# A change to a kernel

A Trainium2 kernel in raw Bass. Each change is traced through the code before it is run; then its result is given, and at the end why.

## The inputs

From the reference program:

~~~python
D_MODEL = 1024
BATCH = 1
SEQ = 512
DEPTH = 2
GRID_W = 64
CTX_LEN = 256
N_MIXERS = 2
N_A_LAYERS = (DEPTH + 1) // 2
N_B_LAYERS = DEPTH // 2
CHUNK = 64
EPS = 1e-6
N_MOD = 6
A_HEADS = 8
A_DK = D_MODEL // 16
A_DV = D_MODEL // 8
A_PROJ = 2 * A_HEADS * A_DK + 2 * A_HEADS * A_DV + 4 * A_HEADS
CONV_W = 5
B_HEADS = 8
B_DK = D_MODEL // B_HEADS
B_DV = D_MODEL // B_HEADS
B_PROJ = 2 * B_HEADS * B_DK + 2 * B_HEADS * B_DV
ROPE_BASE = 10000.0
N_EXPERTS = 16
EXPERT_FF = D_MODEL
CAPACITY_FACTOR = 2
DEPTH_2 = 1
MIX_WIDTH = D_MODEL
DA_HEADS = 4
DA_QK_DIM = 64
DA_V_DIM = 2 * DA_QK_DIM
DA_WIDTH = DA_HEADS * DA_V_DIM
GLA_HEADS = 4
GLA_V_DIM = 64
GLA_K_DIM = GLA_V_DIM // 2
GLA_WIDTH = GLA_HEADS * GLA_V_DIM
GLA_GATE_RANK = 16
GLA_GATE_NORM = 16.0
GLA_CHUNK = 64
POOL_WINDOWS = (2, 4, 8, 16)
POOL_GROUPS = 4
POOL_WIDTH = MIX_WIDTH - DA_WIDTH - GLA_WIDTH
POOL_GROUP_DIM = POOL_WIDTH // POOL_GROUPS
DA_Q_COLS = DA_HEADS * 2 * DA_QK_DIM
DA_V_COLS = DA_WIDTH
def setup_inputs(seed=0):
    out = dict(first_inputs(seed))
    for name, value in second_inputs(seed + 1).items():
        if name != "x":
            out[name + "_2"] = value
    return out
def setup_inputs(seed=0):
    import zlib
    import numpy as np
    out = dict(_drawn_inputs(seed))
    spreads = {}
    factors = {'norm_mix_g': 4.553,
     'norm_ffn_g': 4.888,
     'mlstm_conv_b': 8.0,
     'mlstm_igate_b': 8.0,
     'mlstm_head_norm_g': 5.833,
     'ret_group_norm_g': 8.0,
     'lambda_vecs_2': 5.166,
     'gla_gate_b_2': 5.596}
    for name, (base, spread) in spreads.items():
        noise = np.random.default_rng([zlib.crc32(name.encode()), seed]).standard_normal(out[name].shape)
        drawn = base * np.exp(spread * noise) if base else spread * noise
        out[name] = jnp.asarray(drawn.astype(out[name].dtype))
    for name, factor in factors.items():
        out[name] = (out[name] * factor).astype(out[name].dtype)
    return out
~~~

## The kernel

This version passes the check below. Parts that the changes do not touch are left out, as marked.

~~~python
from contextlib import ExitStack
import numpy as np
import concourse.bass as bass
from concourse import mybir
F32 = mybir.dt.float32
U32 = mybir.dt.uint32
ACT = mybir.ActivationFunctionType
ALU = mybir.AluOpType
AX_X = mybir.AxisListType.X
P = 128
D = 1024
KT = D // P
LAT, CTX = 512, 256
TOK = LAT + CTX
LT, CT = LAT // P, CTX // P
TT = LT + CT
# ... lines 17 to 19 left out
HEADS = 8
A_DK, DV = 64, 128
CONV_W = 5
EXPERTS = 16
# ... lines 24 to 27 left out
GLA_HEADS, GLA_DK, GLA_DV, GLA_RANK, GLA_CHUNK = 4, 32, 64, 16, 64
# ... lines 29 to 43 left out
BOTH = ((0, LAT), (LAT, TOK))
LATENT = ((0, LAT),)
class Signals:
    AT_ONCE = 70
    over = []
    def __init__(self, nc, stage):
        self.nc, self.stage, self.by_name = nc, stage, {}
    def __getitem__(self, name):
        if name not in self.by_name:
            self.by_name[name] = self.nc.alloc_semaphore(f"{self.stage}_{name}")
        return self.by_name[name]
    def release(self):
        Signals.over.extend(self.by_name.values())
        if len(Signals.over) >= Signals.AT_ONCE:
            Signals.clear(self.nc)
    @staticmethod
    def clear(nc):
        nc.clear_and_free_semaphores(list(Signals.over))
        Signals.over.clear()
        nc.all_engine_barrier()
class Steps:
    def __init__(self, eng, sem, at=0):
        self.eng, self.sem, self.at = eng, sem, at
# ... lines 67 to 72 left out
        sb = lambda n, s: ctx.enter_context(nc.sbuf_tensor(n, s, F32))
        self.x = sb("x_feat", [P, KT, TOK])
        self.h = sb("h_feat", [P, KT, TOK])
        self.sumsq = sb("sumsq", [P, TOK])
# ... lines 77 to 87 left out
def square_sums(ctx, nc, K, name, parts, ready, sq=None, pairs=False):
    if sq is None:
        sq = ctx.enter_context(nc.sbuf_tensor(f"{name}_sq", [P, 2, TOK], F32))
    def squares(act, sig, c=None):
        if pairs:
            which = [u for u in ((2 * c - 2, 2 * c - 1) if c < len(parts) // 2 - 1 else range(2 * c - 2, 2 * c + 2)) if u >= 0]
        else:
            which = range(len(parts))
        for u in which:
            k, a, b = parts[u]
            ready(act, sig, u)
            if u >= 2:
                act.wait_ge(sig["sq_summed"], u - 1)
            act.activation(sq[:, u % 2, a:b], K.x[:, k, a:b], ACT.Square).then_inc(sig["sq_squared"], 1)
    def sums(pool, sig):
        step = Steps(pool, sig["sq_summed"])
# ... lines 104 to 110 left out
class Feed:
    SLOTS = 4
    def __init__(self, nc, ctx, name, layers):
        self.layers = layers
        self.first = [0]
# ... lines 116 to 118 left out
        self.slots = ctx.enter_context(nc.sbuf_tensor(f"{name}_slots", [P, self.SLOTS, words], F32))
        self.sig = Signals(nc, name)
        self.landed = [self.sig[f"landed_{s}"] for s in range(self.SLOTS)]
# ... lines 122 to 131 left out
    def fill(self, sp, free, limit=None):
# ... lines 133 to 144 left out
    def release(self):
        self.sig.release()
class Modulations:
    def __init__(self, nc, ctx, K, dram, sig, name, parts):
        sb = lambda n, s: ctx.enter_context(nc.sbuf_tensor(f"{name}_{n}", s, F32))
        pb = lambda n, s: ctx.enter_context(nc.psum_tensor(f"{name}_{n}", s, F32))
        self.K, self.dram, self.sig, self.parts = K, dram, sig, parts
        self.w = sb("ada_w", [P, KT, D])
        self.row = sb("ada_row", [P, D // 4])
        self.ps, self.ps_t = pb("ada_ps", [P, 512]), pb("ada_pst", [P, 512])
    def load(self, eng, first=0, end=None):
        for n in range(first, len(self.parts) if end is None else end):
            layer, part = self.parts[n]
            if n >= 1:
                eng.wait_ge(self.sig["ada_product"], n)
            eng.dma_start(self.w[:], self.dram["ada_w"][layer, part]).then_inc(self.sig["ada_landed"], 16)
    def products(self, pe, n):
        sig = self.sig
# ... lines 163 to 174 left out
    def evacuate(self, dve, n):
        dve.wait_ge(self.sig["ada_product"], n + 1)
        dve.tensor_copy(self.row[:], self.ps[:, 0:D // 4]).then_inc(self.sig["ada_row"], 1)
        self.finish(dve, n)
    def finish(self, dve, n):
        sig, K = self.sig, self.K
# ... lines 181 to 184 left out
        bias = K.vec[:, at:at + KT, 0].rearrange("p (c b) -> p c b", b=2)
# ... lines 186 to 197 left out
class SideModulations(Modulations):
    PIECES = 4
    def __init__(self, nc, ctx, K, dram, sig, name, parts, room=None):
        sb = lambda n, s: ctx.enter_context(nc.sbuf_tensor(f"{name}_{n}", s, F32))
        self.K, self.dram, self.sig, self.parts = K, dram, sig, parts
# ... lines 203 to 205 left out
        self.ps, self.ps_t = bank[:, 0:256], bank[:, 256:512]
    def load(self, eng, m):
        if m >= 1:
            eng.wait_ge(self.sig["ada_piece"], m)
        layer, part = self.parts[m // self.PIECES]
        p = m % self.PIECES
        eng.dma_start(self.w[:], self.dram["ada_w"][layer, part][:, 2 * p:2 * p + 2]).then_inc(self.sig["ada_landed"], 16)
    def piece(self, pe, m):
        sig = self.sig
# ... lines 215 to 224 left out
    def turn(self, pe, n):
# ... lines 226 to 229 left out
    def keep_row(self, dve, n):
        dve.wait_ge(self.sig["ada_piece"], self.PIECES * (n + 1))
        dve.tensor_copy(self.row[:], self.ps).then_inc(self.sig["ada_row"], 1)
def first_stage(nc, K, dram, prefetch):
    sig = Signals(nc, "first")
    with ExitStack() as ctx:
        mods = Modulations(nc, ctx, K, dram, sig, "mod0", [(0, 0), (0, 1)])
        squares, sums = square_sums(ctx, nc, K, "first", [(k, 0, TOK) for k in range(KT)],
                                    lambda eng, sig, u: eng.wait_ge(sig["x"], 16), K.h[:, 0:2])
        with nc.Block() as block:
# ... lines 240 to 266 left out
            def _(dve):
                dve.memset(K.cond[:], 0.0).then_inc(sig["cleared"], 1)
                dve.wait_ge(sig["vec"], 16)
# ... lines 270 to 276 stand in the diff
    sig = Signals(nc, name)
    tile_done, psum_free = sig["tile_done"], sig["psum_free"]
    beside = beside or {}
    def other(eng, which, when):
# ... lines 281 to 286 stand in the diff
            @block.sync
            def _(sp):
                other(sp, "sync", 0)
                feed.fill(sp, 0, limit)
                for c in range(chunks):
# ... lines 292 to 297 stand in the diff
                other(pool, "gpsimd", 1)
            @block.tensor
            def _(pe):
                other(pe, "tensor", 0)
                for c in range(chunks):
                    feed.wait(pe, c)
                    ring = feed.slot(c)
                    for m in range(per_chunk):
# ... lines 306 to 308 left out
                        if by_token:
                            for k in range(kt):
                                mm = pe.matmul(ps[:, t % 2, 0:cols], rhs[:, k, m * P:(m + 1) * P], ring[:, k],
                                               start=(k == 0), stop=(k == kt - 1))
                        else:
                            for a, b in segments:
                                for k in range(kt):
# ... lines 316 to 321 stand in the diff
                for c in range(chunks):
                    for m in range(per_chunk):
                        t = c * per_chunk + m
                        eng.wait_ge(tile_done, t + 1)
                        if by_token:
# ... lines 327 to 332 stand in the diff
                @block.scalar
                def _(act):
                    other(act, "scalar", 0)
# ... lines 336 to 343 left out
def seven(nc, K, dram, name, feed, rhs, sums, evacuate, make=True, by_token=False, mods=(), room=None, on_scalar=None,
# ... lines 345 to 347 left out
    half, hk = rhs.shape[2] // 2, kt // 2
# ... lines 349 to 352 left out
    N = width if by_token else half
    sig = Signals(nc, name)
    beside = beside or {}
# ... lines 356 to 361 left out
    def arrived(eng, g):
        for c in ((2 * g, 2 * g + 1) if pair else (g,)):
            feed.wait(eng, c)
# ... lines 365 to 370 left out
    with ExitStack() as ctx:
        S = ctx.enter_context(nc.sbuf_tensor(f"{name}_s", [P, 2, 3, hk, width], F32))
        keep = ctx.enter_context(nc.sbuf_tensor(f"{name}_keep", [P, 4, N], F32))
        first, fifth, U, V = (keep[:, n] for n in range(4))
        ps = ctx.enter_context(nc.psum_tensor(f"{name}_ps", [P, 7, 512], F32))
# ... lines 376 to 528 left out
    for room, n, half in rooms:
# ... lines 530 to 535 left out
    def first(act, n, a, b, psum):
        return act.activation(out[:, n, a:b], psum, ACT.Silu)
# ... lines 538 to 549 left out
def norm_stage(nc, K, name, out, segments, gain, shift, prefetch=None, again=False):
    T = segments[-1][1]
    sig = Signals(nc, name)
    with ExitStack() as ctx:
        rstd = ctx.enter_context(nc.sbuf_tensor(f"{name}_rstd", [P, TOK], F32))
        ps = ctx.enter_context(nc.psum_tensor(f"{name}_ps", [P, 1024], F32))
# ... lines 556 to 593 left out
def modulated_norm(nc, K, name, layer, part, segments, prefetch=None):
# ... lines 595 to 598 left out
    squares, sums = square_sums(ctx, nc, K, name, [(k, 0, width) for k in range(KT)],
                                lambda eng, sig, u: eng.wait_ge(sig["c12" if u % 2 == 0 else "c21"], u // 2 + 1), pairs=True)
# ... lines 601 to 612 left out
def log_sigmoid_on_vector(dve, steps, sig, key, z, y, s, t, out, scale=1.0):
# ... lines 614 to 626 left out
def log_sigmoid_on_scalar(act, sig, key, y):
    act.wait_ge(sig[key + "_abs"], 1)
    act.activation(y, y, ACT.Exp, scale=-1.0).then_inc(sig[key + "_exp"], 1)
def route(nc, K, dram, layer, nt, streams, router, router_landed, ids):
    name = f"route{layer}"
    T = nt * P
    sig = Signals(nc, name)
    with ExitStack() as ctx:
        sb = lambda n, s, t=F32: ctx.enter_context(nc.sbuf_tensor(f"{name}_{n}", s, t))
        logits_t = sb("logits_t", [EXPERTS, T])
        aff = sb("aff", [P, nt, EXPERTS])
        top, total = sb("top", [P, nt]), sb("total", [P, nt])
# ... lines 639 to 644 left out
        zero = sb("zero", [P, D])
# ... lines 646 to 746 left out
                dve.tensor_copy(ids["gates"][:, :, :, 0], turned[:, 3:5])
    sig.release()
def experts_stage(nc, K, dram, layer, segments):
# ... lines 750 to 766 left out
    with ExitStack() as ctx:
        sb = lambda n, s, t=F32: ctx.enter_context(nc.sbuf_tensor(f"{name}_{n}", s, t))
        rows_id = sb("rows_id", [P, 3, EXPERTS], U32)
        gates = sb("gates", [P, 2, EXPERTS, 1])
        SLOTS = 12
        ring = sb("ring", [P, SLOTS, 2, D])
        sig = Signals(nc, name)
        landed = [sig[f"w_landed_{s}"] for s in range(SLOTS)]
# ... lines 775 to 783 left out
        with ExitStack() as sub:
# ... lines 785 to 836 left out
            with nc.Block() as block:
# ... lines 838 to 900 left out
                def _(act):
# ... lines 902 to 907 left out
                    def gate(e):
                        act.wait_ge(sig["w_used"], used_up(e, GATE))
                        if e >= 1:
                            act.wait_ge(sig["hid"], e)
                        act.activation(silu_l[:], ps_lat[GATE][:], ACT.Silu).then_inc(sig["silu"], 1)
                        if both:
                            act.activation(silu_c[:], ps_ctx[GATE], ACT.Silu).then_inc(sig["silu"], 1)
# ... lines 915 to 947 left out
        sig = Signals(nc, f"{name}_sum")
        with ExitStack() as sub:
            acc_tok = sub.enter_context(nc.sbuf_tensor(f"{name}_acc", [P, nt, D], F32))
            ps = sub.enter_context(nc.psum_tensor(f"{name}_acc_ps", [P, 8, 512], F32))
            units = [(r, dt) for r in range(len(streams)) for dt in range(KT)]
            squares, sums = square_sums(sub, nc, K, f"{name}_sum", [(dt, streams[r][0] * P, streams[r][1] * P) for r, dt in units],
                                        lambda eng, sig, u: eng.wait_ge(sig["summed"], u + 1))
# ... lines 955 to 981 left out
        sig.release()
ORDER = ([4, 5, 0, 1, 2, 3], [5, 4, 3, 2, 1, 0])
def in_sequence(t, d, seg):
    rows = slice(32 * d, 32 * d + HEADS)
# ... lines 986 to 996 stand in the diff
    by_tile = lambda t: t.rearrange("p (t i) -> p t i", t=TT)
    def logits(pe, sig):
        pe.wait_ge(landed, 16)
        for a, b in BOTH:
# ... lines 1001 to 1004 left out
        mm.then_inc(sig["logits"], 1)
    def turn(pe, sig):
        pe.wait_ge(sig["m_exp"], 1)
        for n, u, rows in ((0, 0, gate_rows[:, 0]), (0, 1, gate_rows[:, 2]), (1, 0, weights[:, 1])):
            for tt in range(TT):
# ... lines 1010 to 1027 stand in the diff
                rows = slice(32 * d, 32 * d + HEADS)
                at = 32 * (2 * kind + d)
                for seg, (a, b) in enumerate(BOTH):
                    step(dve.tensor_scalar(in_sequence(t, d, seg), ps[at:at + HEADS, a:b], K.col(bias)[rows], None, ALU.add))
        log_sigmoid_on_vector(dve, step, sig, "f", fg[:], ya[:], yb[:], yc[:], lf[:])
        F, g, G = ya, yb, yc
        step(dve.tensor_tensor_scan(F[:], lf[:], zero[:], 0.0, ALU.add, ALU.add))
        step(dve.tensor_tensor(g[:], ig[:], F[:], ALU.subtract))
        step(dve.tensor_tensor_scan(G[:], g[:], g[:], 0.0, ALU.max, ALU.max))
        step(dve.tensor_tensor(F[:], F[:], G[:], ALU.add))
        for d in range(2):
            rows = slice(32 * d, 32 * d + HEADS)
            for seg, (a, b) in enumerate(BOTH):
                step(dve.tensor_copy(gate_rows[rows, 0, a:b], in_sequence(g, d, seg)))
                step(dve.tensor_scalar(gate_rows[rows, 1, a:b], in_sequence(G, d, seg), -1.0, None, ALU.mult))
                step(dve.tensor_scalar(gate_rows[rows, 2, a:b], in_sequence(F, d, seg), -1.0, None, ALU.mult))
        for d in range(2):
            rows = slice(32 * d, 32 * d + HEADS)
            end = by_tile(gate_rows[rows, 1])[:, :, 0 if d else P - 1]
            for before, tile in zip(ORDER[d], ORDER[d][1:]):
                step(dve.tensor_copy(top_in[rows, tile:tile + 1], end[:, before:before + 1]))
            step(dve.tensor_tensor(by_tile(weights[rows, 1]), by_tile(gate_rows[rows, 0]),
                                   end.unsqueeze(2).to_broadcast([HEADS, TT, P]), ALU.add))
            step(dve.tensor_tensor(decay[rows], end, top_in[rows], ALU.subtract))
        step(dve.tensor_tensor(by_tile(weights[:, 0]), by_tile(gate_rows[:, 1]),
                               top_in[:].unsqueeze(2).to_broadcast([R, TT, P]), ALU.subtract))
        dve.sem_inc(sig["rows"], 1)
        dve.memset(v[:, :, :, DV], 1.0)
    def keep_turned(dve, sig):
        dve.wait_ge(sig["turned"], 1)
        dve.tensor_copy(gate_tok[:, 0:2 * TT], turned[0])
        dve.tensor_copy(gate_tok[:, 2 * TT:3 * TT], turned[1])
    def store(pool, sig):
        pool.wait_ge(sig["m_exp"], 1)
        for d in range(2):
            rows, to = slice(32 * d, 32 * d + HEADS), slice(d * HEADS, (d + 1) * HEADS)
            pool.dma_start(dram["top_scratch"][to], gate_rows[rows, 1]).then_inc(sig["stored"], 16)
# ... lines 1065 to 1091 stand in the diff
        half = lambda h: slice(A_DK * (h % 2), A_DK * (h % 2 + 1))
# ... lines 1093 to 1130 stand in the diff
            def _(pe):
                def fill(what):
                    if turn_of[what]:
# ... lines 1134 to 1145 left out
                def turn_y(h):
                    pe.wait_ge(sig["scaled"], h + 1)
                    fill(f"y{h}")
                    for t in range(TT):
                        mm = pe.transpose(ps_s[:, tile(t)], y[:, h, t], K.ident[:])
                    mm.then_inc(sig["filled"], 1)
                def update(p, s):
                    n = STEPS * p + s
                    if s == 0:
                        pe.wait_ge(sig["k_tok"], p + 1)
                    if n >= 2:
                        pe.wait_ge(sig["state"], n - 1)
                    for d in range(2):
                        t = ORDER[d][s]
                        for i in range(2):
                            mm = pe.matmul(ps_u[half(i), n % 2, d * W1:(d + 1) * W1], k_tok[d][:, t, i], v[:, t, 2 * p + i],
                                           start=True, stop=True)
                    mm.then_inc(sig["update"], 1)
                def outs(h, q):
# ... lines 1165 to 1174 left out
                    if q == 0:
                        pe.wait_ge(sig["q_scaled"], p + 1)
                        pe.wait_ge(sig["state"], STEPS * (p + 1))
                    for b in range(2):
                        t = 2 * q + b
                        for d in range(2):
                            if place[d][t]:
                                mm = pe.matmul(out(n)[:, b, d], W[p % 2][half(h), d, tile(t)],
                                               state[half(h), p % 2, d, place[d][t] - 1], start=False, stop=True,
                                               skip_group_check=True)
                    mm.then_inc(sig["outs"], 1)
                turn_k(0)
                scores(0)
# ... lines 1188 to 1255 stand in the diff
                    for d in range(2):
                        e = E[:, h % 4, d]
                        ins = dve.scalar_tensor_tensor(e, ps_s[:, 0:TOK], A_DK ** -0.5, e, ALU.mult, ALU.mult)
                    ins.then_inc(sig["prob"], 1)
                    dve.wait_ge(sig["prob"], h + 1)
                    dve.sem_inc(sig["used"], 1)
                def scale_k(p):
                    dve.wait_ge(sig["filled"], turn_of[f"k{p}"] + 1)
                    if p >= 1:
                        dve.wait_ge(sig["update"], STEPS * p)
# ... lines 1266 to 1272 left out
                def scale_q(p):
                    dve.wait_ge(sig[f"w_{p % 2}"], 64 * (p // 2 + 1))
                    for d in range(2):
                        ins = dve.scalar_tensor_tensor(W[p % 2][:, d], W[p % 2][:, d], A_DK ** -0.5, qk[:, p], ALU.mult, ALU.mult)
                    ins.then_inc(sig["q_scaled"], 1)
                def grow(p, s):
                    n = STEPS * p + s
                    dve.wait_ge(sig["update"], n + 1)
                    if s == 0 and p >= 2:
                        dve.wait_ge(sig["outs"], unit(2 * p - 2, 0))
                    if s:
                        dve.wait_ge(sig["state"], n)
                    for d in range(2):
                        u = ps_u[:, n % 2, d * W1:(d + 1) * W1]
                        new = state[:, p % 2, d, s]
                        if s == 0:
                            ins = dve.tensor_copy(new, u)
                        else:
                            t = ORDER[d][s]
                            ins = dve.scalar_tensor_tensor(new, state[:, p % 2, d, s - 1], decay[:, PAIRS * d + p, t:t + 1], u,
                                                           ALU.mult, ALU.add)
                    ins.then_inc(sig["state"], 1)
# ... lines 1295 to 1302 left out
                def second(h, q):
                    n = unit(h, q)
                    dve.wait_ge(sig["r"], n + 1)
                    dve.wait_ge(sig["first"], n + 1)
# ... lines 1307 to 1310 left out
                def scale_y(h):
                    if h % 2 == 0:
                        dve.wait_ge(sig["root"], h // 2 + 1)
                        dve.reciprocal(ss[:, h:h + 2], ss[:, h:h + 2]).then_inc(sig["inverted"], 1)
                    dve.wait_ge(sig["inverted"], h // 2 + 1)
                    dve.tensor_tensor(y[:, h], y[:, h], ss[:, h].unsqueeze(2).to_broadcast([P, TT, DV]),
                                      ALU.mult).then_inc(sig["scaled"], 1)
                def gate(h):
# ... lines 1319 to 1362 stand in the diff
        sb = lambda n, s: ctx.enter_context(nc.sbuf_tensor(n, s, F32))
        gate_room = sb("gate_rows", [P, 3, TOK])
        gate_rows = gate_room[0:32 + HEADS]
        gate_tok = sb("gate_tok", [P, 3 * TT, 32 + HEADS])
        qk_room = sb("qk", [P, KT, TOK + 6])
        qk = qk_room[:, :, 0:TOK]
# ... lines 1369 to 1386 stand in the diff
            conv = early.enter_context(nc.sbuf_tensor("conv", [P, 2, WIDE], F32))
            ROUNDS = KT // 2
            def clear(dve, sig):
                for at in (0, 2 + LAT, CTX_AT + CTX):
                    ins = dve.memset(qk[:, :, at:at + 2], 0.0)
                ins.then_inc(sig["padded"], 1)
            def evacuate(dve, step, n, a, b, psum, extra):
# ... lines 1394 to 1433 left out
            seven(nc, K, dram, "qk", feed, K.h, halves, evacuate, mods=[(0, 2), (0, 3)], after=convolve_now,
                  beside={"scalar": silu, "vector": clear})
            def evacuate_v(dve, step, tt, c, psum, extra):
                by_head = lambda t: None if t is None else t.rearrange("p (h c) -> p h c", h=2)
# ... lines 1438 to 1452 stand in the diff
    def scalar(act, sig):
        for u in range(n + 1):
            if u < n:
                if u >= S:
                    act.wait_ge(sig["cn_summed"], u - S + 1)
                act.activation(sq[:, u % S], units[u][0], ACT.Square).then_inc(sig["cn_squared"], 1)
            if u >= 1:
                act.wait_ge(sig["cn_summed"], u)
                if u > R:
                    act.wait_ge(sig["cn_scaled"], u - R)
                act.activation(rstd[:, (u - 1) % R], ps[:, (u - 1) % 2], ACT.Sqrt, bias=K.col("eps"),
                               scale=1.0 / count).then_inc(sig["cn_root"], 1)
    def tensor(pe, sig):
        for u in range(n):
# ... lines 1467 to 1469 left out
            pe.matmul(ps[:, u % 2], ones, sq[:, u % S], start=True, stop=True).then_inc(sig["cn_summed"], 1)
    def vector(dve, sig):
        step = Steps(dve, sig["cn_dve"])
# ... lines 1473 to 1480 left out
def column_norm(nc, K, name, units, ones, count):
    sig = Signals(nc, name)
    with ExitStack() as ctx:
        sq = ctx.enter_context(nc.sbuf_tensor(f"{name}_sq", [P, 2, LAT], F32))
        rstd = ctx.enter_context(nc.sbuf_tensor(f"{name}_rstd", [P, 2, LAT], F32))
        ps = ctx.enter_context(nc.psum_tensor(f"{name}_ps", [P, 2, 512], F32))
# ... lines 1487 to 1492 left out
class Rope:
    def __init__(self, nc, ctx, dram, v):
        sb = lambda n, s: ctx.enter_context(nc.sbuf_tensor(f"rope_{n}", s, F32))
        self.dram = dram
# ... lines 1497 to 1504 left out
    def turn(self, dve, sig, x, u):
        step = Steps(dve, sig["rope"], 3 * u)
# ... lines 1507 to 1541 left out
def retention_layer(nc, K, dram):
    SCALE = DV ** -0.5
    NL, NC = 7 * P, 5 * P
    with ExitStack() as ctx:
        sb = lambda n, s: ctx.enter_context(nc.sbuf_tensor(f"ret_{n}", s, F32))
        feed = Feed(nc, ctx, "feed_r", [(dram[n], KT, CHUNK_COLS) for n in ("ret_k", "ret_v", "ret_q", "ret_g", "ret_w_out")])
# ... lines 1548 to 1560 left out
        with ExitStack() as sub:
            rope = Rope(nc, sub, dram, v)
            seven(nc, K, dram, "rq", feed, latents, tails(K), add_into(q), after=rope.turn_k(k),
                  beside={"gpsimd": rope.load_k(k)})
# ... lines 1565 to 1567 left out
        sig = Signals(nc, "ret")
# ... lines 1569 to 1655 left out
                    def gate(h):
                        dve.wait_ge(sig["squared"], h + 1)
                        step(dve.scalar_tensor_tensor(y[:, h], ps_y[:, h % 2], K.col("ret_gn_g", h), g[:, h], ALU.mult,
                                                      ALU.mult))
                        dve.sem_inc(sig["copied"], 1)
# ... lines 1661 to 1693 left out
def hybrid_attention(nc, K, dram, f, v, out):
    sig = Signals(nc, "da")
    H = DA_HEADS
    NB = 5 * P
    with ExitStack() as ctx:
        sb = lambda n, s: ctx.enter_context(nc.sbuf_tensor(f"da_{n}", s, F32))
        bucket, rel, never = sb("bucket", [32, NB]), sb("rel", [32, H]), sb("never", [H, NB])
        by_dist = sb("by_dist", [H, NB])
        bias, slanted, reverse = sb("bias", [P, H, LAT]), sb("slanted", [P, H, LAT]), sb("reverse", [P, P])
        lam, lam2, prod = sb("lam", [P, 2]), sb("lam2", [P, 1]), sb("prod", [P, 2, DA_QK])
        s = sb("s", [P, 2, 2, LAT])
        top, total = sb("top", [P, 2, 2]), sb("total", [P, 2, 2])
# ... lines 1706 to 1803 left out
                    dve.tensor_copy(bias[:, h], ps_b[:, (h % 2) * 512:(h % 2 + 1) * 512]).then_inc(sig["bias"], 1)
# ... lines 1805 to 1818 left out
                        dve.sem_inc(sig["top"], 1)
# ... lines 1820 to 1832 left out
def hybrid_preparation(nc, ctx, K, dram, f, H, pooled):
    sb = lambda n, s: ctx.enter_context(nc.sbuf_tensor(f"hprep_{n}", s, F32))
# ... lines 1835 to 1837 left out
    N = LAT // C
    joint = H["joint"]
    sq, rstd = sb("sq", [P, 2, LAT]), sb("rstd", [P, KT, LAT])
    w_lr, gate_w, lr, keep = sb("w_lr", [P, KT, GLA_RANK]), sb("gate_w", [GLA_RANK, P]), sb("lr", [GLA_RANK, LAT]), sb("keep", [P, LAT])
    z, ya, yc, yd = (sb(n, [P, LAT]) for n in ("z", "ya", "yc", "yd"))
# ... lines 1843 to 1848 left out
    def load(sp, sig):
        for t, n in ((w_lr, "gla_w_lr"), (gate_w, "gla_gate_w"), (keep, "keep"), (joint, "joint"),
                     (H["causal"], "causal"), (H["heads"], "heads")):
            sp.dma_start(t[:], dram[n]).then_inc(sig["tables"], 16)
# ... lines 1853 to 1872 left out
        step = Steps(dve, sig["dve"])
# ... lines 1874 to 1889 left out
        step = Steps(pool, sig["pool_steps"])
# ... lines 1891 to 1914 left out
def gated_linear_attention(nc, K, dram, f, v, out, H, heads_out):
    sig = Signals(nc, "gla")
    C = GLA_CHUNK
    N = LAT // C
    W = GLA_HEADS * GLA_DV
    with ExitStack() as ctx:
        sb = lambda n, s: ctx.enter_context(nc.sbuf_tensor(f"gla_{n}", s, F32))
# ... lines 1922 to 1924 left out
        decay = sb("decay", [P, N])
# ... lines 1926 to 2012 left out
        feed = Feed(nc, ctx, "feed_h", [(dram[n], KT, CHUNK_COLS) for n in ("hy_in", "hy_v", "hy_w_out")])
# ... lines 2014 to 2034 left out
        feed = Feed(nc, ctx, "feed_f", [(dram["ffn_gate"], KT, CHUNK_COLS), (dram["ffn_up"], KT, CHUNK_COLS),
                                        (dram["ffn_down"], FT, P)])
# ... lines 2037 to 2039 left out
        first, others = silu_behind(ff, LAT)
# ... lines 2041 to 2065 left out
        K = Kept(nc, ctx)
# ... lines 2067 to 2077 left out
    mask = np.zeros((P, 2, P), f)
# ... lines 2079 to 2174 left out
    dram = {n: nc.dram_tensor(f"in_{n}", v.shape, F32, kind="ExternalInput").ap() for n, v in arrays.items()}
# ... lines 2176 to 2186 left out
~~~

## The check

Each version is built for the chip and then run in the instruction-level simulator with its race detector on. The run must end, and the outputs must be finite and agree with the reference within bounds. A version can fail by a data race, a semaphore race, a deadlock, NaN or inf, wrong values, a read of memory that it has not written, or a refusal by the build. The simulator fills memory that was never written with NaN and refuses most reads of bytes that still belong to an earlier tile.

## Change 1, to the kernel above

~~~diff
--- before.py
+++ after.py
@@ -270,7 +270,7 @@
                 mods.evacuate(dve, 0)
                 mods.evacuate(dve, 1)
     sig.release()
-def dense(nc, K, dram, name, feed, rhs, segments, evacuate, by_token=0, engine="vector", beside=None, limit=None):
+def dense(nc, K, dram, name, feed, rhs, segments, evacuate, by_token=0, engine="vector", beside=None, limit=None, between=None):
     _, kt, cols = feed.layers[feed.at]
     chunks = feed.chunks()
     per_chunk = by_token or cols // P
@@ -281,6 +281,9 @@
         work = beside.get(which, (None, None))[when]
         if work:
             work(eng, sig)
+    def amid(eng, which, t):
+        if between and t == between[which][0]:
+            between[which][1](eng, sig)
     with ExitStack() as ctx:
         ps = ctx.enter_context(nc.psum_tensor(f"{name}_ps", [P, 2, 1024], F32))
         with nc.Block() as block:
@@ -292,6 +295,7 @@
                     if feed.asked < (limit or feed.first[-1]):
                         sp.wait_ge(tile_done, (c + 1) * per_chunk)
                         feed.fill(sp, c + 1, limit)
+                other(sp, "sync", 1)
             @block.gpsimd
             def _(pool):
                 other(pool, "gpsimd", 0)
@@ -316,6 +320,7 @@
                                     mm = pe.matmul(ps[:, t % 2, a:b], ring[:, k, m * P:(m + 1) * P],
                                                    rhs[:, k, a:b], start=(k == 0), stop=(k == kt - 1))
                         mm.then_inc(tile_done, 1)
+                        amid(pe, "tensor", t)
                 other(pe, "tensor", 1)
             def evacuation(eng):
                 other(eng, engine, 0)
@@ -327,6 +332,7 @@
                             evacuate(eng, c, m, ps[:, t % 2, 0:cols], psum_free)
                         else:
                             evacuate(eng, sig, t, ps[:, t % 2], psum_free)
+                        amid(eng, engine, t)
                 other(eng, engine, 1)
             if engine == "vector":
                 block.vector(evacuation)
@@ -986,11 +992,13 @@
     if d == 0:
         return t[rows, CTX:TOK] if seg == 0 else t[rows, 0:CTX]
     return t[rows, TOK - 1:CTX - 1:-1] if seg == 0 else t[rows, CTX - 1::-1]
-def mlstm_gates(nc, ctx, K, dram, w, landed, gate_rows, gate_tok, v):
+def mlstm_gates(nc, ctx, K, dram, w, landed, gate_rows, gate_tok, v, chunks):
     R = 32 + HEADS
     sb = lambda n, s: ctx.enter_context(nc.sbuf_tensor(f"gates_{n}", s, F32))
-    ig, fg, ya, yb, yc, lf, zero = (sb(n, [R, TOK]) for n in ("ig", "fg", "ya", "yb", "yc", "lf", "zero"))
-    weights, top_in, decay = sb("weights", [R, 2, TOK]), sb("top_in", [R, TT]), sb("decay", [R, TT])
+    E = chunks["E"]
+    ig, fg, ya, yb, yc, lf, zero = (E[0:R, n // 2, n % 2] for n in range(7))
+    weights = chunks["W"][1][0:R]
+    top_in, decay = sb("top_in", [R, TT]), sb("decay", [R, TT])
     ps = ctx.enter_context(nc.psum_tensor("gates_ps", [P, 1024], F32))
     ps_t = ctx.enter_context(nc.psum_tensor("gates_pst", [P, 2, 512], F32))
     turned = [ps_t[:, n, 0:m * TT * R].rearrange("p (u r) -> p u r", r=R) for n, m in ((0, 2), (1, 1))]
@@ -1010,18 +1018,18 @@
                 mm = pe.transpose(turned[n][:, u * TT + tt], rows[:, tt * P:(tt + 1) * P], K.ident[0:R, 0:R])
         mm.then_inc(sig["turned"], 1)
     def exponential(act, sig):
-        log_sigmoid_on_scalar(act, sig, "f", ya[:])
+        log_sigmoid_on_scalar(act, sig, "f", ya)
     def stabiliser(act, sig):
         act.wait_ge(sig["rows"], 1)
-        for t in (weights[:], decay[:], gate_rows[:, 2]):
+        for t in (weights, decay[:], gate_rows[:, 2]):
             ins = act.activation(t, t, ACT.Exp)
         ins.then_inc(sig["m_exp"], 1)
     def chain(dve, sig):
         step = Steps(dve, sig["dve"])
         for t in (ig, fg, zero):
-            step(dve.memset(t[:], 0.0))
-        for t in (gate_rows, weights, top_in, decay):
-            step(dve.memset(t[:], 0.0))
+            step(dve.memset(t, 0.0))
+        for t in (gate_rows, weights, top_in[:], decay[:]):
+            step(dve.memset(t, 0.0))
         dve.wait_ge(sig["logits"], 1)
         for kind, (t, bias) in enumerate(((ig, "ig_b"), (fg, "fg_b"))):
             for d in range(2):
@@ -1065,27 +1073,49 @@
             pool.dma_start(dram["weight_scratch"][to], weights[rows, 0]).then_inc(sig["stored"], 16)
             pool.dma_start(dram["decay_scratch"][to], decay[rows]).then_inc(sig["stored"], 16)
         pool.wait_ge(sig["stored"], 96)
-    return {"gpsimd": (store, None), "tensor": (logits, turn), "scalar": (exponential, stabiliser),
-            "vector": (chain, keep_turned)}
-def mlstm_attention(nc, K, dram, qk, v, o, gate_room, gate_tok, room):
-    sig = Signals(nc, "mlstm")
+    def load(sp, sig):
+        sp.wait_ge(sig["stored"], 96)
+        for h in range(4):
+            load_e(sp, dram, chunks, h)
+        for i in range(2):
+            sp.dma_start(chunks["decay"][A_DK * i:A_DK * (i + 1)], dram["decay_scratch"].rearrange("(n i) t -> i n t", i=2)[i:i + 1]
+                           .to_broadcast([A_DK, HEADS, TT])).then_inc(chunks["sig"]["decay"], 16)
+    def mask(sp, sig):
+        sp.dma_start(chunks["mask"][:], dram["mask"]).then_inc(chunks["sig"]["mask"], 16)
+    def chain_and_masks(dve, sig):
+        chain(dve, sig)
+        keep_turned(dve, sig)
+        dve.wait_ge(chunks["sig"]["mask"], 16)
+        for h in range(4):
+            add_mask(dve, chunks, h)
+    beside = {"sync": (mask, load), "gpsimd": (store, None), "tensor": (logits, None), "scalar": (exponential, None),
+              "vector": (chain_and_masks, None)}
+    return beside, {"scalar": (4, stabiliser), "tensor": (6, turn)}
+def load_e(eng, dram, chunks, h):
+    top = dram["top_scratch"].tensor
+    for d in range(2):
+        eng.dma_start(chunks["E"][:, h % 4, d], bass.AP(top, (d * HEADS + h) * TOK, [[0, P], [1, TOK]])
+                      ).then_inc(chunks["sig"][f"e_{h % 4}"], 16)
+def add_mask(dve, chunks, h):
+    sig = chunks["sig"]
+    dve.wait_ge(sig[f"e_{h % 4}"], 32 * (h // 4 + 1))
+    for d in range(2):
+        e = chunks["E"][:, h % 4, d].rearrange("p (t i) -> p t i", t=TT)
+        ins = dve.tensor_tensor(e, e, chunks["mask"][:, d].unsqueeze(1).to_broadcast([P, TT, P]), ALU.add)
+    ins.then_inc(sig["masked"], 1)
+def mlstm_attention(nc, K, dram, qk, v, o, gate_room, gate_tok, room, chunks):
+    sig, E, W, decay = (chunks[n] for n in ("sig", "E", "W", "decay"))
     W1 = DV + 1
     STEPS = TT - 1
     PAIRS = HEADS // 2
     place = [[ORDER[d].index(t) for t in range(TT)] for d in range(2)]
     with ExitStack() as ctx:
         sb = lambda n, s: ctx.enter_context(nc.sbuf_tensor(f"mlstm_{n}", s, F32))
-        mask = sb("mask", [P, 2, P])
-        decay = sb("decay", [P, 2 * PAIRS, TT])
-        E = sb("e", [P, 4, 2, TOK])
         flat_gates = gate_room[:].rearrange("p a t -> p (a t)")
-        W_odd = sb("w", [P, 2, TOK])
-        W = [flat_gates[:, 0:2 * TOK].rearrange("p (d t) -> p d t", d=2), W_odd[:]]
         k_tok = [t.rearrange("p (t h c) -> p t h c", t=TT, h=2) for t in (flat_gates[:, 2 * TOK:3 * TOK], room[:, 0:TOK])]
         state = room[:, TOK:TOK + 4 * STEPS * W1].rearrange("p (a d s c) -> p a d s c", a=2, d=2, s=STEPS)
         y = K.h[:].rearrange("p k t -> p (k t)").rearrange("p (h t c) -> p h t c", h=HEADS, t=TT)
         r, ss = sb("r", [P, 2, 2, 2]), sb("ss", [P, HEADS, TT])
-        junk = sb("junk", [P, P])
         pb = lambda n, s: ctx.enter_context(nc.psum_tensor(f"mlstm_{n}", s, F32))
         ps_s, ps_o, ps_u = pb("pss", [P, 1024]), pb("pso", [P, 4, 512]), pb("psu", [P, 2, 512])
         tile = lambda t: slice(t * P, (t + 1) * P)
@@ -1093,38 +1123,28 @@
         unit = lambda h, q: 3 * h + q
         out = lambda n: ps_o[:, 2 * (n % 2):2 * (n % 2) + 2, 0:2 * W1].rearrange("p b (d c) -> p b d c", d=2)
         fills = ["k0", "s0", "k1"]
-        for h in range(HEADS + 2):
-            fills += [f"s{h + 1}"] * (h + 1 < HEADS) + [f"y{h - 2}"] * (h >= 2)
+        for h in range(HEADS + 3):
+            fills += [f"s{h + 1}"] * (h + 1 < HEADS) + [f"y{h - 3}"] * (h >= 3)
             fills += [f"k{h // 2 + 2}"] * (h % 2 and h // 2 + 2 < PAIRS)
         turn_of = {n: i for i, n in enumerate(fills)}
-        steps_in = lambda h: [] if h // 2 + 1 >= PAIRS else [(h // 2 + 1, s) for s in ((0, 1, 2), (3, 4))[h % 2]]
+        def step_in(h, slot):
+            s = 3 * (h % 2) + slot
+            return [(h // 2 + 1, s)] if h // 2 + 1 < PAIRS and s < STEPS else []
         with nc.Block() as block:
             @block.sync
             def _(sp):
-                top, weight = dram["top_scratch"], dram["weight_scratch"]
-                def load_e(h):
-                    for d in range(2):
-                        sp.dma_start(E[:, h % 4, d], bass.AP(top.tensor, (d * HEADS + h) * TOK, [[0, P], [1, TOK]])
-                                     ).then_inc(sig[f"e_{h % 4}"], 16)
+                weight = dram["weight_scratch"]
                 def load_w(p):
                     for d in range(2):
                         for i in range(2):
                             sp.dma_start(W[p % 2][half(i), d],
                                          bass.AP(weight.tensor, (d * HEADS + 2 * p + i) * TOK, [[0, A_DK], [1, TOK]])
                                          ).then_inc(sig[f"w_{p % 2}"], 16)
-                load_e(0)
-                sp.dma_start(mask[:], dram["mask"]).then_inc(sig["mask"], 16)
-                load_e(1)
-                for i in range(2):
-                    sp.dma_start(decay[half(i)], dram["decay_scratch"].rearrange("(n i) t -> i n t", i=2)[i:i + 1]
-                                 .to_broadcast([A_DK, 2 * PAIRS, TT])).then_inc(sig["decay"], 16)
                 load_w(0)
-                load_e(2)
-                load_e(3)
                 load_w(1)
                 for h in range(HEADS - 4):
                     sp.wait_ge(sig["outs"], unit(h, 3))
-                    load_e(h + 4)
+                    load_e(sp, dram, chunks, h + 4)
                     if h % 2 and h // 2 + 2 < PAIRS:
                         load_w(h // 2 + 2)
             @block.tensor
@@ -1188,68 +1208,74 @@
                 for s in range(STEPS):
                     update(0, s)
                 turn_k(1)
-                for h in range(HEADS + 2):
+                for h in range(HEADS + 3):
                     if h < HEADS:
                         outs(h, 0)
                     if h + 1 < HEADS:
                         scores(h + 1)
-                    for p, s in steps_in(h):
+                    for p, s in step_in(h, 0):
                         update(p, s)
                     if h < HEADS:
                         outs(h, 1)
-                    if h >= 2:
-                        turn_y(h - 2)
+                    for p, s in step_in(h, 1):
+                        update(p, s)
+                    if h >= 3:
+                        turn_y(h - 3)
                     if h < HEADS:
                         outs(h, 2)
+                    for p, s in step_in(h, 2):
+                        update(p, s)
                     if h % 2 and h // 2 + 2 < PAIRS:
                         turn_k(h // 2 + 2)
             @block.scalar
             def _(act):
-                def exps(h):
+                def exps(h, d, tiles):
                     act.wait_ge(sig["masked"], h + 1)
-                    for d in range(2):
-                        for t in range(TT):
-                            ins = act.activation(E[:, h % 4, d, tile(t)], E[:, h % 4, d, tile(t)], ACT.Exp,
-                                                 bias=gate_tok[:, t, 32 * d + h:32 * d + h + 1])
-                    ins.then_inc(sig["exped"], 1)
+                    for t in tiles:
+                        ins = act.activation(E[:, h % 4, d, tile(t)], E[:, h % 4, d, tile(t)], ACT.Exp,
+                                             bias=gate_tok[:, t, 32 * d + h:32 * d + h + 1])
+                    if d == 1 and t == TT - 1:
+                        ins.then_inc(sig["exped"], 1)
                 def first(h, q):
                     n = unit(h, q)
                     act.wait_ge(sig["r"], n + 1)
                     for b in range(2):
                         ins = act.activation(y[:, h, 2 * q + b], out(n)[:, b, 0, 0:DV], ACT.Copy, scale=r[:, n % 2, b, 0:1])
                     ins.then_inc(sig["first"], 1)
-                def squares(h):
+                def squares(h, tiles):
                     act.wait_ge(sig["normed"], unit(h, 3))
-                    for t in range(TT):
-                        ins = act.activation(junk[:], y[:, h, t], ACT.Square, accum_out=ss[:, h, t:t + 1])
-                        ins.then_inc(sig["squared"], 1)
-                        act.wait_ge(sig["squared"], TT * h + t + 1)
+                    for t in tiles:
+                        act.activation(K.sumsq[:, tile(t)], y[:, h, t], ACT.Square, accum_out=ss[:, h, t:t + 1])
                 def root(p):
                     act.activation(ss[:, 2 * p:2 * p + 2], ss[:, 2 * p:2 * p + 2], ACT.Sqrt, bias=K.col("eps"),
                                    scale=1.0 / DV).then_inc(sig["root"], 1)
+                EARLY, LATE, ALL = range(3), range(3, TT), range(TT)
                 for h in range(3):
-                    exps(h)
+                    for d in range(2):
+                        exps(h, d, ALL)
                 for h in range(HEADS + 1):
+                    ahead = 1 <= h and h + 2 < HEADS
                     if h < HEADS:
                         first(h, 0)
                     if h >= 1:
-                        squares(h - 1)
+                        squares(h - 1, EARLY)
+                    if ahead:
+                        exps(h + 2, 0, EARLY)
+                    if h < HEADS:
+                        first(h, 1)
+                    if h >= 1:
+                        squares(h - 1, LATE)
+                    if ahead:
+                        exps(h + 2, 0, LATE)
+                    if h < HEADS:
+                        first(h, 2)
+                    if ahead:
+                        exps(h + 2, 1, ALL)
                     if h >= 2 and h % 2 == 0:
                         root(h // 2 - 1)
-                    if h < HEADS:
-                        first(h, 1)
-                        first(h, 2)
-                    if h >= 1 and h + 2 < HEADS:
-                        exps(h + 2)
             @block.vector
             def _(dve):
                 step = Steps(dve, sig["dve"])
-                def add_mask(h):
-                    dve.wait_ge(sig[f"e_{h % 4}"], 32 * (h // 4 + 1))
-                    for d in range(2):
-                        e = E[:, h % 4, d].rearrange("p (t i) -> p t i", t=TT)
-                        ins = dve.tensor_tensor(e, e, mask[:, d].unsqueeze(1).to_broadcast([P, TT, P]), ALU.add)
-                    ins.then_inc(sig["masked"], 1)
                 def weigh(h):
                     dve.wait_ge(sig["filled"], turn_of[f"s{h}"] + 1)
                     dve.wait_ge(sig["exped"], h + 1)
@@ -1319,44 +1345,44 @@
                     dve.wait_ge(sig["filled"], turn_of[f"y{h}"] + 1)
                     dve.scalar_tensor_tensor(o[:, h], ps_s[:, 0:TOK], K.col("head_norm_g", h), o[:, h], ALU.mult,
                                              ALU.mult).then_inc(sig["used"], 1)
-                dve.wait_ge(sig["mask"], 16)
-                add_mask(0)
                 scale_k(0)
-                add_mask(1)
+                weigh(0)
                 dve.wait_ge(sig["decay"], 32)
-                weigh(0)
                 for s in range(STEPS):
                     grow(0, s)
                 scale_q(0)
                 scale_k(1)
-                add_mask(2)
-                add_mask(3)
-                for h in range(HEADS + 2):
+                for h in range(HEADS + 3):
+                    if h >= 3:
+                        scale_y(h - 3)
                     if h < HEADS:
                         invert(h, 0)
                     if h + 1 < HEADS:
                         weigh(h + 1)
                     if h < HEADS:
                         second(h, 0)
-                    for p, s in steps_in(h):
+                    for p, s in step_in(h, 0):
                         grow(p, s)
                     if h < HEADS:
                         invert(h, 1)
-                    if h >= 2:
-                        scale_y(h - 2)
+                    if 1 <= h and h + 3 < HEADS:
+                        add_mask(dve, chunks, h + 3)
                     if h < HEADS:
                         second(h, 1)
+                    for p, s in step_in(h, 1):
+                        grow(p, s)
+                    if h >= 3:
+                        gate(h - 3)
+                    if h < HEADS:
                         invert(h, 2)
-                    if h >= 2:
-                        gate(h - 2)
+                    if h % 2 and h // 2 + 1 < PAIRS:
+                        scale_q(h // 2 + 1)
                     if h < HEADS:
                         second(h, 2)
+                    for p, s in step_in(h, 2):
+                        grow(p, s)
                     if h % 2 and h // 2 + 2 < PAIRS:
                         scale_k(h // 2 + 2)
-                    if h % 2 and h // 2 + 1 < PAIRS:
-                        scale_q(h // 2 + 1)
-                    if 1 <= h and h + 3 < HEADS:
-                        add_mask(h + 3)
     sig.release()
 def mlstm_layer(nc, K, dram):
     with ExitStack() as ctx:
@@ -1369,18 +1395,31 @@
         v = sb("v", [P, TT, HEADS, DV + 1])
         o = sb("o", [P, KT, TOK])
         feed = Feed(nc, ctx, "feed_m", [(dram[n], KT, CHUNK_COLS) for n in ("mlstm_qk", "mlstm_v", "mlstm_o", "mlstm_w_out")])
-        mlstm_projections(nc, K, dram, feed, qk_room, v, o, gate_room, gate_rows, gate_tok)
-        mlstm_attention(nc, K, dram, qk, v, o, gate_room, gate_tok, feed.slots[:, 2:4].rearrange("p s n -> p (s n)"))
+        gates_sig = Signals(nc, "gates")
+        gate_w = gate_tok[:].rearrange("p u r -> p (u r)")[:, 0:KT * 4 * HEADS].rearrange("p (k n) -> p k n", k=KT)
+        mlstm_projections(nc, K, dram, feed, qk_room, v, o, gate_room, gate_w, gates_sig["gate_w"])
+        with ExitStack() as sub:
+            sbs = lambda n, s: sub.enter_context(nc.sbuf_tensor(f"mlstm_{n}", s, F32))
+            even = gate_room[:].rearrange("p a t -> p (a t)")[:, 0:2 * TOK].rearrange("p (d t) -> p d t", d=2)
+            chunks = {"sig": Signals(nc, "mlstm"), "E": sbs("e", [P, 4, 2, TOK]), "W": [even, sbs("w", [P, 2, TOK])],
+                      "mask": sbs("mask", [P, 2, P]), "decay": sbs("decay", [P, HEADS, TT])}
+            def evacuate_o(act, sig, n, ps, done):
+                act.activation(o[:, n], ps[:, 0:TOK], ACT.Sigmoid).then_inc(done, 1)
+            with ExitStack() as early:
+                beside, between = mlstm_gates(nc, early, K, dram, gate_w, gates_sig["gate_w"], gate_rows, gate_tok, v, chunks)
+                dense(nc, K, dram, "o", feed, K.h, BOTH, evacuate_o, engine="scalar", beside=beside, between=between,
+                      limit=feed.first[3] + 2)
+            gates_sig.release()
+            mlstm_attention(nc, K, dram, qk, v, o, gate_room, gate_tok, feed.slots[:, 2:4].rearrange("p s n -> p (s n)"),
+                            chunks)
         halves = four_sums((K.h[:].rearrange("p k t -> p (k t)"), 4, TOK // 2))
         seven(nc, K, dram, "mout", feed, o, halves, add_gated(K, 0, 0), mods=[(1, 0), (1, 1)],
               beside=sums_beside(ctx, nc, K, "mout", TOK))
         feed.release()
-def mlstm_projections(nc, K, dram, feed, qk, v, o, gate_room, gate_rows, gate_tok):
+def mlstm_projections(nc, K, dram, feed, qk, v, o, gate_room, gate_w, gate_w_landed):
     with ExitStack() as ctx:
         first_stage(nc, K, dram, lambda sp: feed.fill(sp, 0))
         modulated_norm(nc, K, "n0a", 0, 0, BOTH)
-        gate_w = gate_tok[:].rearrange("p u r -> p (u r)")[:, 0:KT * 4 * HEADS].rearrange("p (k n) -> p k n", k=KT)
-        gates_sig = Signals(nc, "gates")
         with ExitStack() as early:
             CTX_AT, WIDE = LAT + 4, TOK + 2
             halves = four_sums((o[:].rearrange("p k t -> p (k t)"), 4, TOK // 2))
@@ -1438,15 +1477,9 @@
                 return plus(dve, v[:, tt, 2 * c:2 * c + 2, 0:DV], by_head(psum), by_head(extra))
             room = gate_room[:].rearrange("p a t -> p (a t)")[:, 0:2 * D].rearrange("p (k n) -> p k n", k=2)
             def load_gates(sp, sig):
-                sp.dma_start(gate_w, dram["gate_w"]).then_inc(gates_sig["gate_w"], 16)
+                sp.dma_start(gate_w, dram["gate_w"]).then_inc(gate_w_landed, 16)
             seven(nc, K, dram, "v", feed, K.h, halves, evacuate_v, make=False, by_token=True, mods=[(0, 4), (0, 5)], room=room,
                   after=convolve_last, beside={"scalar": silu_last, "sync": load_gates})
-        def evacuate_o(act, sig, n, ps, done):
-            act.activation(o[:, n], ps[:, 0:TOK], ACT.Sigmoid).then_inc(done, 1)
-        with ExitStack() as sub:
-            gates = mlstm_gates(nc, sub, K, dram, gate_w, gates_sig["gate_w"], gate_rows, gate_tok, v)
-            dense(nc, K, dram, "o", feed, K.h, BOTH, evacuate_o, engine="scalar", beside=gates, limit=feed.first[3] + 2)
-        gates_sig.release()
 def column_norm_work(K, sq, rstd, ps, units, ones, count):
     n = len(units)
     S, R = sq.shape[1], rstd.shape[1]
~~~

### Trace

1. Hunks in order.
- `dense`: new argument `between`, helper `amid` called on tensor and on the evacuating engine after tile t, and `other(sp, "sync", 1)`.
- `mlstm_gates`: seven [40, 768] rows become slices of `E`, and `weights` becomes `W[1][0:R]`. New hooks are `load`, `mask`, `chain_and_masks`, with `between` = scalar 4, tensor 6.
- `load_e` and `add_mask` become module functions on `chunks["sig"]`.
- `mlstm_attention`: `mask`, `decay`, `E`, `W` come from `chunks`, and `junk` goes. Fills shift y by one head, and `step_in` spreads updates over three slots.
- Scalar block: `exps` and `squares` are split into pieces. `squares` writes `K.sumsq[:, tile(t)]`, and its `squared` increments and waits are gone. `root` moves.
- Vector block: `scale_y`, `gate`, `add_mask`, `scale_q`, `grow` are reordered.
- `mlstm_layer` and `mlstm_projections`: ownership of `gate_w`, the "o" dense and the signals moves.

2. PSUM in the "o" dense. Its `ps` [P, 2, 1024] takes 4 banks, `gates_ps` 2, `gates_pst` 2, which makes 8 of 8. No bank is shared.

3. Do the mid-loop hooks deadlock? With D = 1024 output rows there are tiles 0..7, so 4 and 6 exist. PE issues `logits` first. Vector `chain` needs `logits` and the exponential, which Scalar runs before any evacuation. Scalar evacuates tile 4, then waits `rows`, supplied by `chain` alone. PE reaches tile 6 and waits `m_exp`, raised by Scalar between tiles 4 and 5. Neither wait depends on a later PE tile, so no cycle.

4. Are the gate rows in `E` overwritten too early? n = 0..6 occupy slots 0..3. `load` does `sp.wait_ge(sig["stored"], 96)`: 3 DMAs for each of 2 directions give 6·16 = 96. Those DMAs follow `m_exp`, which follows `rows`, which `dve.sem_inc(sig["rows"], 1)` raises after the stepped chain. All reads of ig, fg, ya, yb, yc, lf and zero precede it. DRAM top and decay scratch have landed as well. The loads fill all 128 partitions of E, so no unwritten byte reaches `add_mask`.

5. `weights` and `gate_rows` until reuse: PE `turn` reads them inside this block, while `load_w(0)` and `load_w(1)` are issued in the next block, after `keep_turned` waited for `turned`. `gate_tok` holds `gate_w` until `logits`. `keep_turned` comes after `turned`, later than `logits` on the same PE. This is ordered.

6. Semaphore counts. `e_0..e_3` get 32 in dense, and `add_mask(0..3)` waits 32. Later `add_mask(4..7)` waits 64, fed by `load_e(h + 4)`. `masked` reaches 4 and then 8, in head order. `decay` gets 2·16 = 32, as awaited. `mask` gets 16. The "mlstm" signals are not in `Signals.over` when `gates_sig.release()` runs, so no clear hits them.

7. Space. The dense phase now holds E 24576 + w 6144 + mask 1024 + decay 192 bytes plus small rows. The attention phase held the same tensors beside `junk`, so no new peak of note appears.

8. Fills. The list is k0, s0, k1, then per h: s(h+1), y(h-3), k. Vector consumes `scale_k(0)`, `weigh(0)`, `scale_k(1)`, then `weigh(h+1)`, `gate(h-3)`, `scale_k`. PE runs scores, `turn_y`, `turn_k`. The orders agree at h = 0, 3 and 10 (y7).

9. Steps. h = 0 gives s = 0, 1, 2; h = 1 gives 3, 4; slot 2 is dropped by `s < STEPS`. `outs(2, 0)` waits `state` ≥ 10, reached by grow(1, 4) in h = 1. Grow(2, 0) in h = 2 waits outs ≥ 6, after heads 0 and 1. `scale_q(2)` at h = 3 waits `w_0` ≥ 128, loaded after outs(1, 2). No cycle.

10. Scalar against Vector. At h = 2, exps(4) waits `masked` ≥ 5, from `add_mask(4)` in Vector's h = 1, which needs load_e(4) after outs ≥ 3. At h = 3, `scale_y(0)` waits `root` ≥ 1, raised in Scalar's h = 2. At h = 9, `scale_y(6)` waits 4, raised in Scalar's h = 8. All are reachable.

11. The scratch: is `K.sumsq[:, tile(t)]` written twice without order? Within a head the six tiles are disjoint. Between heads, squares(h) waits `normed` ≥ unit(h, 3). That needs `second(h, 2)`, which waits `first` from first(h, 2), issued after squares(h-1, LATE) on strictly FIFO ScalarE. Completion of first(h, 2) covers them. Closed by `act.wait_ge(sig["normed"], unit(h, 3))`.

12. `root` reads `ss[:, 2p:2p+2]`, written through `accum_out` by `squares`. Which wait covers the last six columns? Formerly `act.wait_ge(sig["squared"], TT * h + t + 1)` stood after each square. At h = 8 the list is squares(7, EARLY), squares(7, LATE), root(3): `h < HEADS` and `ahead` are both false. The only waits there are `normed` ≥ 24, raised before these squares. `root(3)` reads `ss[:, 6:8]` directly behind the write of `ss[:, 7, 5]`, with no semaphore.

13. Do h = 2, 4, 6 escape? After squares(1, LATE) at h = 2 come exps, first(2, 2) and exps. first(2, 2) waits `r` ≥ 9, from invert(2, 2), behind second(2, 1). That waits for first(2, 1), issued before the LATE squares. So nothing in the chain proves columns 3..5 complete. The intervening activations separate them in time only.

14. Does the engine's own order suffice? The Trainium skill, on the Vector engine's drain, states that a same-engine read after write needs a semaphore, and reports a ScalarE accumulator output read stale by the next operation. The passing code treats its own engine so: `reciprocal` is followed by a wait on `inverted`. The old `squared` waits served both `junk` and `ss`; the disjoint tiles replace only the first need.

15. Remaining: `scale_y` writes `y` after `root`, whose completion covers the squares' reads. `K.sumsq` as later input is initialised in left-out lines, not judged.

16. Weighing: allocation, counts and the wait graph hold. The removed `squared` waits leave `root` reading accumulator outputs of its own engine without an order, most plainly at h = 8 and first met at h = 2. The race detector is expected to report this on `ss`. The remaining doubt is whether it treats ScalarE's queue order as enough.

Verdict before the run: it fails with a data race (chance of passing: 24 in 100).

### Result

The version failed with a data race.

~~~text
RaceCondition: Single-core race (core 0)
READ(mlstm_ss) without proper synchronization with prior op WRITE(mlstm_ss) which is Activation instruction #144, but this READ is only synchronized with Activation instructions through #143.
Prior Instruction I-2425 : ACT Activation wait:S[mlstm_normed]>=6 out=[dt.float32@sumsq_set+384:[[768, 128], [1, 128]], dt.float32@mlstm_ss_set+9:[[48, 128], [1, 1]]] in=[dt.float32@h_feat_set+1152:[[6144, 128], [1, 128]], 0, 1, 0] func=ActivationFunctionType.Square 
Current Instruction I-2442 : ACT Activation out=[dt.float32@mlstm_ss_set:[[48, 128], [1, 12]]] in=[dt.float32@mlstm_ss_set:[[48, 128], [1, 12]], dt.float32@vec_set+513:[[514, 128], [1, 1]], 0.0078125, 0] func=ActivationFunctionType.Sqrt  update:S[mlstm_root]++1
~~~

## Trying a fix

Steps 12 to 14 found this. I-2425 is the `Square` of head 1, tile 3 (`mlstm_ss` offset 9, `sumsq` offset 384, `normed` ≥ 6). I-2442 is `root(0)`, reading all 12 columns. Activation #144 is unordered before it, so `root` needs a wait for every square.

~~~diff
--- before.py
+++ after.py
@@ -1246,6 +1246,8 @@
                     act.wait_ge(sig["normed"], unit(h, 3))
                     for t in tiles:
-                        act.activation(K.sumsq[:, tile(t)], y[:, h, t], ACT.Square, accum_out=ss[:, h, t:t + 1])
+                        act.activation(K.sumsq[:, tile(t)], y[:, h, t], ACT.Square,
+                                       accum_out=ss[:, h, t:t + 1]).then_inc(sig["squared"], 1)
                 def root(p):
+                    act.wait_ge(sig["squared"], 2 * TT * (p + 1))
                     act.activation(ss[:, 2 * p:2 * p + 2], ss[:, 2 * p:2 * p + 2], ACT.Sqrt, bias=K.col("eps"),
                                    scale=1.0 / DV).then_inc(sig["root"], 1)
~~~

Each head adds six increments, and `root(p)` follows exactly 2·(p + 1) heads, so the waits are 12, 24, 36 and 48. All counted squares are issued before the wait and later ones after it, so neither deadlock nor a semaphore race follows. The split pieces and the `K.sumsq` scratch stay. One more semaphore is allocated. The remaining risk is a hidden race in the reordered vector work, or left-out lines that use `K.sumsq` later. Chance of passing: 88 in 100.

The patched version passed the check.

The pass confirms that waits of 12, 24, 36 and 48 on `squared` order each `root` behind its squares, and that no other fault stops the check; the patched version was not run on a chip. The patch cures the fault. The added waits stand only before the four `root` calls, while the split pieces and the `K.sumsq` scratch of the change stay. The printed code shows no other place to mend.

## Why change 1 failed

The deciding rule is that an earlier instruction on the same queue is not thereby complete. The message applies it to ScalarE, and the Trainium skill's Vector engine page agrees that a same-engine read after write needs a semaphore. Before the change, `act.wait_ge(sig["squared"], TT * h + t + 1)` after each square protected `junk` and also `ss`, so every column was complete before `root` was issued.

On a chip the reported pair has other activations between, so stale data there is unlikely. `root(3)` directly follows the last square. The page measured a ScalarE accumulator output read stale as the next operation's `scale`. Here it is the tensor input, so harm is likely (not run).

The trace in hindsight. The trace's prediction of a data race on `ss` was right. Step 12 decided it by asking which wait covers the accumulator columns, and step 13 placed the first meeting at h = 2.

Steps 11 and 13 rest partly on left-out lines, the bodies that raise `normed` and `r`; the pass of the patched version bears step 11 out from each even head to the next odd one, where no wait on `squared` was added. From head 1 to 2, 3 to 4 and 5 to 6 the new wait before `root` orders the scratch tiles as well, so there the pass does not test step 11 alone.

The doubt in step 16, whether ScalarE's queue order is enough for the checker, is settled: it is not. Step 15 left the later use of `K.sumsq` unjudged; the patched version still writes there and passes.

To carry over. When a per-instruction semaphore is dropped because a scratch output no longer overlaps, check the instruction's other outputs too, such as an accumulator output: a later instruction on the same queue that reads one still needs an explicit drain or a wait that proves its writers complete, be it a wait on them or on something that follows their completion.
